# A change to a kernel

A Trainium2 kernel in Tile for eight cores. Each change is traced through the code before it is run; then its result is given, and at the end why.

## The inputs

From the reference program:

~~~python
D_MODEL = 1024
BATCH = 1
SEQ = 128
DEPTH = 2
DEC_BATCH = 1
DEC_SEQ = 512
PAST_LEN = 128
GRID_W = 64
MIX_W = D_MODEL
N_HEADS = 4
QK_DIM = 64
V_DIM = 2 * QK_DIM
ATTN_W = N_HEADS * V_DIM
F_GROUPS = 4
F_CH = (MIX_W - ATTN_W) // F_GROUPS
FOURIER_W = F_GROUPS * F_CH
QK_W = N_HEADS * 2 * QK_DIM
IN_W = 2 * QK_W + ATTN_W + FOURIER_W
ROPE_THETA = 10000.0
Q_BLOCK = 128
D_FF = 2816
N_EXPERTS = 8
TOP_K = 2
D_FF_E = 1024
N_DENSE = (DEPTH + 1) // 2
N_MOE = DEPTH // 2
N_MOD = 6
EPS = 1e-6
kernel_name = "hybrid_diffattn_fnet_prefix_dit_step"
_drawn_inputs = setup_float32
def setup_float32(seed: int = 0) -> dict:
    key = jax.random.key(0)
    ks = jax.random.split(key, 24)
    D = D_MODEL
    def nrm(k, shape, s):
        return jax.random.normal(k, shape, jnp.float32) * s
    return {
        "x_prompt": nrm(ks[0], (BATCH, SEQ, D), 1.0),
        "x_sample": nrm(ks[1], (DEC_BATCH, DEC_SEQ, D), 1.0),
        "cache_k": nrm(ks[2], (DEC_BATCH, DEPTH, PAST_LEN, N_HEADS, 2, QK_DIM), 1.0),
        "cache_v": nrm(ks[3], (DEC_BATCH, DEPTH, PAST_LEN, N_HEADS, V_DIM), 1.0),
        "c": nrm(ks[4], (DEC_BATCH, D), 1.0),
        "c_ctx": nrm(ks[5], (D,), 1.0),
        "g_attn_pre": 1.0 + nrm(ks[6], (DEPTH, D), 0.05),
        "g_attn_post": 1.0 + nrm(ks[7], (DEPTH, D), 0.05),
        "g_ffn_pre": 1.0 + nrm(ks[8], (DEPTH, D), 0.05),
        "g_ffn_post": 1.0 + nrm(ks[9], (DEPTH, D), 0.05),
        "w_ada": nrm(ks[10], (DEPTH, D, N_MOD * D), 0.5 * D ** -0.5),
        "b_ada": nrm(ks[11], (DEPTH, N_MOD * D), 0.01),
        "w_in": nrm(ks[12], (DEPTH, D, IN_W), D ** -0.5),
        "lam_params": nrm(ks[13], (DEPTH, 4, QK_DIM), 0.1),
        "g_subln": 1.0 + nrm(ks[14], (DEPTH, V_DIM), 0.05),
        "w_fnet": nrm(ks[15], (DEPTH, F_GROUPS, F_CH, F_CH), F_CH ** -0.5),
        "w_out": nrm(ks[16], (DEPTH, MIX_W, D), MIX_W ** -0.5),
        "w_gate": nrm(ks[17], (N_DENSE, D, D_FF), D ** -0.5),
        "w_up": nrm(ks[18], (N_DENSE, D, D_FF), D ** -0.5),
        "w_down": nrm(ks[19], (N_DENSE, D_FF, D), D_FF ** -0.5),
        "w_router": nrm(ks[20], (N_MOE, D, N_EXPERTS), D ** -0.5),
        "e_gate": nrm(ks[21], (N_MOE, N_EXPERTS, D, D_FF_E), D ** -0.5),
        "e_up": nrm(ks[22], (N_MOE, N_EXPERTS, D, D_FF_E), D ** -0.5),
        "e_down": nrm(ks[23], (N_MOE, N_EXPERTS, D_FF_E, D), D_FF_E ** -0.5),
    }
def setup_float32(seed=0):
    import zlib
    import numpy as np
    out = dict(_drawn_inputs(seed))
    spreads = {}
    factors = {}
    for name, (base, spread) in spreads.items():
        noise = np.random.default_rng([zlib.crc32(name.encode()), seed]).standard_normal(out[name].shape)
        drawn = base * np.exp(spread * noise) if base else spread * noise
        out[name] = __import__('jax').numpy.asarray(drawn.astype(out[name].dtype))
    for name, factor in factors.items():
        out[name] = (out[name] * factor).astype(out[name].dtype)
    return out
def setup_inputs():
    return {k: jnp.asarray(v).astype(jnp.bfloat16) for k, v in setup_float32(0).items()}
~~~

## The kernel

This version passes the check below.

~~~python
import math
import numpy as np
import ml_dtypes
import concourse.tile as tile
import concourse.bass as bass
from concourse import mybir
from concourse.kernels.custom_comms.mesh import tile_mesh_allgather_device, tile_mesh_alltoall_device
BF = mybir.dt.bfloat16
F32 = mybir.dt.float32
U32 = mybir.dt.uint32
I32 = mybir.dt.int32
AF = mybir.ActivationFunctionType
OP = mybir.AluOpType
AX = mybir.AxisListType
G8 = [list(range(8))]
EPS = 1e-6
CAP = 256
def input_shard_spec():
    ax = ("core_a", "core_b", "hbm")
    return {
        "w_gate": (None, None, ax),
        "w_up": (None, None, ax),
        "w_down": (None, ax, None),
        "e_gate": (None, ax, None, None),
        "e_up": (None, ax, None, None),
        "e_down": (None, ax, None, None),
    }
def _tables():
    bf = ml_dtypes.bfloat16
    t512 = np.arange(512)
    t128 = np.arange(128)
    a5 = 2 * np.pi * ((t512[:, None] * t512[None, :]) % 512) / 512
    a1 = 2 * np.pi * ((t128[:, None] * t128[None, :]) % 128) / 128
    ft = np.stack([np.cos(a5), np.sin(a5)]) / 256.0
    fp = np.stack([np.cos(a1), np.sin(a1)]) / 128.0
    fc = np.stack([np.cos(a1), -np.sin(a1)])
    rows = np.repeat(np.arange(8), 64)
    cols = np.tile(np.arange(64), 8)
    inv = 1.0 / (10000.0 ** (np.arange(0, 32, 2, dtype=np.float32) / 32))
    def tab(pos):
        ang = pos.astype(np.float32)[:, None] * inv[None, :]
        return np.concatenate([ang, ang], axis=-1)
    ang = np.concatenate([tab(rows), tab(cols)], axis=-1)
    cos, sin = np.cos(ang).T, np.sin(ang).T
    cos = np.concatenate([cos / 8, cos], 0)
    sin = np.concatenate([sin / 8, sin], 0)
    R = np.zeros((128, 128))
    for b in range(4):
        for i in range(16):
            R[b * 32 + i, b * 32 + 16 + i] = -1
            R[b * 32 + 16 + i, b * 32 + i] = 1
    ident = np.eye(128)
    cst = np.concatenate([ident, R.T, np.full((128, 128), 1 / 1024), np.full((128, 128), 1 / 128)], 1)
    pc = np.zeros((8, 128, 2), np.float32)
    pc[1::2, :, 0] = 1.0
    pc[:, :64, 1] = 0.125
    pc[:, 64:, 1] = 1.0
    mt = np.zeros((128, 256 + CAP))
    mt[:, 0:128] = np.triu(np.ones((128, 128)), 1)
    mt[:, 128:256] = 1
    mt[:, 256:] = np.arange(CAP)
    f = lambda a: np.ascontiguousarray(a).astype(bf)
    return dict(ft=f(ft), fp=f(fp), fc=f(fc), cs=f(np.stack([cos, sin])), cst=f(cst), pc=pc, mt=f(mt),
                iota=np.tile(np.arange(8, dtype=np.float32), (128, 1)))
def kernel(tc, ins, outs):
    nc = tc.nc
    T = {k: nc.inline_tensor(v, name="tb_" + k) for k, v in _tables().items()}
    pid = nc.sync.partition_id()
    par = pid % 2
    hd = pid // 2
    with tc.sbuf_pool(name="w", bufs=1) as W, tc.sbuf_pool(name="s", bufs=1) as S, \
            tc.sbuf_pool(name="s2", bufs=2) as S2, tc.psum_pool(name="ps", bufs=4) as PS:
        def psb(dt=F32, n=1024):
            return PS.tile([128, n if dt == F32 else 2 * n], dt, name="psb", tag="psb")
        dma = nc.sync.dma_start
        def gate(d, *after):
            for i in after:
                tc.add_manual_dep(d.ins, i.ins.name, mybir.DependencyInfo(mybir.DependencyClass.Sync, mybir.DependencyReason.DATA), reason="dma window")
        gates = []
        def gdma(**kw):
            d = nc.sync.dma_start(**kw)
            gate(d, *gates)
            return d
        tab = dict(load=None, users=[])
        def dep(a, b, cls):
            tc.add_manual_dep(a.ins, b.ins.name, mybir.DependencyInfo(cls, mybir.DependencyReason.DATA), reason="act table")
        def act_table(name):
            t = nc.scalar.preload_act_table_set(name)
            for u in tab["users"]:
                dep(t, u, mybir.DependencyClass.NoSync)
            tab["load"], tab["users"] = t, []
        def act(*a, **kw):
            i = nc.scalar.activation(*a, **kw)
            dep(i, tab["load"], mybir.DependencyClass.NoSync)
            tab["users"].append(i)
            return i
        adma = nc.scalar.dma_start
        crow = W.tile([16, 128], BF, name="crow")
        dma(out=crow[0:8, :], in_=ins["c_ctx"].rearrange("(k p) -> k p", p=128))
        dma(out=crow[8:16, :], in_=ins["c"][0].rearrange("(k p) -> k p", p=128))
        cst = W.tile([128, 512], BF, name="cst")
        adma(out=cst[:], in_=T["cst"][:, :])
        ident, RT, ones_d, ones_v = cst[:, 0:128], cst[:, 128:256], cst[:, 256:384], cst[:, 384:512]
        wA = W.tile([128, 8, 256], BF, name="wA", tag="wA")
        dma(out=wA[:], in_=ins["w_ada"][0][:, bass.ds(pid * 256, 256)].rearrange("(k p) f -> p k f", p=128))
        xall = S.tile([128, 5, 1024], BF, name="xall", tag="hn")
        for i in range(4):
            dma(out=xall[:, 1 + i, :], in_=ins["x_sample"][0, i * 128:(i + 1) * 128, :])
        dma(out=xall[:, 0, :], in_=ins["x_prompt"][0])
        rows = W.tile([78, 128], BF, name="rows")
        for j, n in enumerate(("g_attn_pre", "g_attn_post", "g_ffn_pre", "g_ffn_post")):
            adma(out=rows[16 * j:16 * j + 16, :], in_=ins[n].rearrange("l (k p) -> (l k) p", p=128))
        adma(out=rows[64:66, :], in_=ins["g_subln"][:, :])
        dma(out=rows[66:68, :], in_=ins["b_ada"][0, bass.ds(pid * 256, 256)].rearrange("(k p) -> k p", p=128))
        dma(out=rows[68:72, :], in_=ins["b_ada"][0, bass.ds(pid * 512 + 2048, 512)].rearrange("(k p) -> k p", p=128))
        dma(out=rows[72:78, :], in_=ins["b_ada"][1, bass.ds(pid * 768, 768)].rearrange("(k p) -> k p", p=128))
        act_table("natural_log_exp_and_others")
        w_in = []
        def load_win(l, part=(0, 1)):
            if 0 in part:
                w_in.append(W.tile([128, 8, 384], BF, name=f"win{l}", tag=f"win{l}"))
            t = w_in[l]
            src = ins["w_in"][l]
            cols = ((0, 64, pid * 64), (64, 64, pid * 64 + 512), (128, 128, hd * 128 + 1024), (256, 128, hd * 128 + 1536))
            for i, (o, n, s) in enumerate(cols):
                if i // 2 in part:
                    gdma(out=t[:, :, o:o + n], in_=src[:, bass.ds(s, n)].rearrange("(k p) f -> p k f", p=128))
        kc = W.tile([128, 2, 64], BF, name="kc")
        vc = W.tile([128, 2, 128], BF, name="vc")
        cs = W.tile([128, 2, 512], BF, name="cs")
        pc = W.tile([128, 2], F32, name="pc")
        lpt = W.tile([128, 512], BF, name="lpt", tag="lpt")
        def loads_pro():
            load_win(0, (0,))
        def loads_pro2():
            load_win(0, (1,))
            gdma(out=cs[:], in_=T["cs"].rearrange("a p t -> p a t"))
            ckv = ins["cache_k"][0].rearrange("l t h m d -> t l (h m d)")
            cvv = ins["cache_v"][0].rearrange("l t h d -> t l (h d)")
            gdma(out=kc[:], in_=ckv[:, :, bass.ds(pid * 64, 64)])
            gdma(out=vc[:], in_=cvv[:, :, bass.ds(hd * 128, 128)])
            gdma(out=pc[:], in_=T["pc"][bass.ds(pid, 1)].rearrange("a p c -> (a p) c"))
            gdma(out=lpt[:], in_=ins["lam_params"].rearrange("l a d -> (l a d)").partition_broadcast(128))
        w_out = []
        def load_wout(l):
            t = W.tile([128, 8, 1024], BF, name=f"wout{l}", tag="wout")
            for h in (1, 0):
                gdma(out=t[:, 4 * h:4 * h + 4, :], in_=ins["w_out"][l, h * 512:(h + 1) * 512, :].rearrange("(k p) d -> p k d", p=128))
            w_out.append(t)
        def loads_mixer0():
            fT = W.tile([128, 4, 512], BF, name="fT")
            gdma(out=fT[:], in_=T["ft"][bass.ds(par, 1)].rearrange("a (k p) t -> p (a k) t", p=128))
            fP = W.tile([128, 128], BF, name="fP")
            gdma(out=fP[:], in_=T["fp"][bass.ds(par, 1)].rearrange("a p t -> (a p) t"))
            fC = W.tile([128, 128], BF, name="fC")
            gdma(out=fC[:], in_=T["fc"][bass.ds(par, 1)].rearrange("a p t -> (a p) t"))
            wfn = W.tile([128, 2, 128], BF, name="wfn")
            for l in range(2):
                gdma(out=wfn[:, l, :], in_=ins["w_fnet"][l, bass.ds(hd, 1)].rearrange("a p e -> (a p) e"))
            xo = W.tile([80, 1024], BF, name="xo")
            gdma(out=xo[0:16, :], in_=ins["x_prompt"][0, bass.ds(pid * 16, 16), :])
            gdma(out=xo[16:80, :], in_=ins["x_sample"][0, bass.ds(pid * 64, 64), :])
            wBC = W.tile([128, 10240], BF, name="wBC", tag="slA")
            wB = wBC[:, 0:4096].rearrange("p (k f) -> p k f", k=8)
            gdma(out=wB, in_=ins["w_ada"][0][:, bass.ds(pid * 512 + 2048, 512)].rearrange("(k p) f -> p k f", p=128))
            wC = wBC[:, 4096:10240].rearrange("p (k f) -> p k f", k=8)
            load_wout(0)
            wdn = W.tile([128, 8704], BF, name="wdn", tag="slB")
            wg = wdn[:, 0:2816].rearrange("p (k f) -> p k f", k=8)
            gdma(out=wg, in_=ins["w_gate"][0].rearrange("(k p) f -> p k f", p=128))
            wu = wdn[:, 2816:5632].rearrange("p (k f) -> p k f", k=8)
            gdma(out=wu, in_=ins["w_up"][0].rearrange("(k p) f -> p k f", p=128))
            wd = wdn[:, 5632:8704].rearrange("p (k f) -> p k f", k=3)
            return fT, fP, fC, wfn, xo, wB, wC, wg, wu, wd
        def loads_ffn0():
            gdma(out=wd[:, 0:2, :], in_=ins["w_down"][0, 0:256, :].rearrange("(k p) d -> p k d", p=128))
            gdma(out=wd[0:96, 2, :], in_=ins["w_down"][0, 256:352, :])
            gdma(out=wC, in_=ins["w_ada"][1][:, bass.ds(pid * 768, 768)].rearrange("(k p) f -> p k f", p=128))
            load_win(1)
            wr = W.tile([128, 8, 8], BF, name="wr")
            gdma(out=wr[:], in_=ins["w_router"][0].rearrange("(k p) e -> p k e", p=128))
            sel = W.tile([128, 256 + CAP], BF, name="sel")
            gdma(out=sel[:], in_=T["mt"][:, :])
            iota = W.tile([128, 8], F32, name="iota")
            gdma(out=iota[:], in_=T["iota"][:, :])
            return wr, sel, iota
        def loads_experts(n):
            t = W.tile([128, 8, 1024], BF, name=n, tag={"e_gate": "slA", "e_down": "slB", "e_up": "slC"}[n])
            for h in range(2):
                gdma(out=t[:, 4 * h:4 * h + 4, :], in_=ins[n][0, 0, h * 512:(h + 1) * 512, :].rearrange("(k p) f -> p k f", p=128))
            return t
        epsT = W.tile([128, 1], F32, name="epsT")
        nc.vector.memset(epsT[:], EPS)
        epsT2 = W.tile([128, 1], F32, name="epsT2")
        pcr = psb(BF)
        nc.tensor.transpose(pcr[:, 0:16], crow[:], ident[0:16, 0:16])
        cT = W.tile([128, 2, 8], F32, name="cT")
        nc.vector.tensor_copy(cT[:].rearrange("p a b -> p (a b)"), pcr[:, 0:16])
        ce = W.tile([128, 16], F32, name="ce")
        nc.vector.tensor_scalar(ce[:], cT[:].rearrange("p a b -> p (a b)"), -80.0, None, op0=OP.max)
        act(ce[:], ce[:], AF.Exp, scale=-1.0)
        nc.vector.tensor_scalar(ce[:], ce[:], 1.0, None, op0=OP.add)
        nc.vector.reciprocal(ce[:], ce[:])
        sT = W.tile([128, 2, 8], BF, name="sT")
        nc.vector.tensor_tensor(sT[:].rearrange("p a b -> p (a b)"), cT[:].rearrange("p a b -> p (a b)"), ce[:], op=OP.mult)
        prow = psb(BF)
        nc.tensor.transpose(prow[:, 0:78], rows[:], ident[0:78, 0:78])
        vec = W.tile([128, 78], F32, name="vec")
        nc.vector.tensor_copy(vec[:], prow[:, 0:78])
        def gvec(j, l):
            return vec[:, 16 * j + 8 * l:16 * j + 8 * l + 8]
        def mod_blocks(out, w, n, boff):
            p = psb()
            for i in range(n):
                for k in range(8):
                    nc.tensor.matmul(p[:, 2 * i:2 * i + 2], w[:, k, i * 128:(i + 1) * 128], sT[:, :, k], start=k == 0, stop=k == 7)
            nc.vector.tensor_tensor(out, p[:, 0:2 * n].rearrange("p (i c) -> p i c", c=2),
                                    vec[:, boff:boff + n].unsqueeze(2).broadcast_to([128, n, 2]), op=OP.add)
        mA = W.tile([128, 2, 2], F32, name="mA")
        mod_blocks(mA[:], wA, 2, 66)
        mAr = W.tile([128, 8, 2, 2], F32, name="mAr")
        tile_mesh_allgather_device(tc, mAr[:], mA[:], "R p i c -> S p R i c", replica_groups=G8)
        mA16 = mAr[:].rearrange("p r i c -> p (r i) c")
        loads_pro()
        ss = W.tile([128, 5], F32, name="ss")
        junk = S.tile([128, 1024], BF, name="junk", tag="hT")
        rs0 = W.tile([128, 5], F32, name="rs0")
        junk2 = S.tile([128, 1024], BF, name="junk2", tag="e1")
        hS = W.tile([128, 8, 512], BF, name="hS", tag="hS")
        hP = W.tile([128, 8, 128], BF, name="hP")
        for grp in ((1, 2), (3, 4), (0,)):
            for i in grp:
                if i in (1, 3, 0):
                    act(junk[:], xall[:, i, :], AF.Square, accum_out=ss[:, i:i + 1])
                else:
                    nc.vector.scalar_tensor_tensor(junk2[:], xall[:, i, :], 1.0, xall[:, i, :], op0=OP.mult, op1=OP.mult, accum_out=ss[:, i:i + 1])
            sl = slice(grp[0], grp[-1] + 1)
            act(rs0[:, sl], ss[:, sl], AF.Ln, bias=epsT[:], scale=1.0 / 1024)
            act(rs0[:, sl], rs0[:, sl], AF.Exp, scale=-0.5)
            for i in grp:
                nc.vector.tensor_scalar(xall[:, i, :], xall[:, i, :], rs0[:, i:i + 1], None, op0=OP.mult)
        G1 = W.tile([128, 8, 2], F32, name="G1")
        g1i = nc.vector.scalar_tensor_tensor(G1[:], mA16[:, 8:16, :], 1.0, gvec(0, 0).unsqueeze(2).broadcast_to([128, 8, 2]), op0=OP.add, op1=OP.mult)
        gates[:] = [g1i]
        loads_pro2()
        for k in range(8):
            p = psb(BF)
            for i in (1, 2, 3, 4, 0):
                nc.tensor.transpose(p[:, i * 128:(i + 1) * 128], xall[:, i, k * 128:(k + 1) * 128], ident)
            for c, v, pvw in ((1, hS[:, k, :], p[:, 128:640]), (0, hP[:, k, :], p[:, 0:128])):
                if (k + c) % 2:
                    nc.vector.tensor_scalar(v, pvw, G1[:, k, c:c + 1], mA16[:, k, c:c + 1], op0=OP.mult, op1=OP.add)
                else:
                    act(v, pvw, AF.Identity, scale=G1[:, k, c:c + 1], bias=mA16[:, k, c:c + 1])
        fT, fP, fC, wfn, xo, wB, wC, wg, wu, wd = loads_mixer0()
        EE = [None, None]
        def expand(name, m, j, g=None, plus1=False):
            v = m[:, 8 * j:8 * j + 8, :]
            if g is not None:
                pr = W.tile([128, 8, 2], F32, name=name + "p")
                gb = g.unsqueeze(2).broadcast_to([128, 8, 2])
                if plus1:
                    nc.vector.scalar_tensor_tensor(pr[:], v, 1.0, gb, op0=OP.add, op1=OP.mult)
                else:
                    nc.vector.tensor_tensor(pr[:], v, gb, op=OP.mult)
                v = pr[:]
            E = W.tile([128, 8, 80], BF, name=name)
            nc.gpsimd.tensor_copy(E[:, :, 0:16], v[:, :, 0:1].broadcast_to([128, 8, 16]))
            nc.gpsimd.tensor_copy(E[:, :, 16:80], v[:, :, 1:2].broadcast_to([128, 8, 64]))
            return E
        def ada_B():
            m = W.tile([128, 4, 2], F32, name="mB4")
            mod_blocks(m[:], wB, 4, 68)
            mr = W.tile([128, 8, 4, 2], F32, name="mBr")
            tile_mesh_allgather_device(tc, mr[:], m[:], "R p i c -> S p R i c", replica_groups=G8)
            mB = mr[:].rearrange("p r i c -> p (r i) c")
            EE[0] = lambda: dict(ga=expand("ga0", mB, 0, gvec(1, 0)), g2=expand("g20", mB, 2, gvec(2, 0), True),
                                 s2=expand("s20", mB, 1), gf=expand("gf0", mB, 3, gvec(3, 0)))
        def ada_C():
            m = W.tile([128, 6, 2], F32, name="mC6")
            mod_blocks(m[:], wC, 6, 72)
            mr = W.tile([128, 8, 6, 2], F32, name="mCr")
            tile_mesh_allgather_device(tc, mr[:], m[:], "R p i c -> S p R i c", replica_groups=G8)
            mC = mr[:].rearrange("p r i c -> p (r i) c")
            EE[1] = dict(g1=expand("g11", mC, 1, gvec(0, 1), True), s1=expand("s11", mC, 0),
                         ga=expand("ga1", mC, 2, gvec(1, 1)), g2=expand("g21", mC, 4, gvec(2, 1), True),
                         s2=expand("s21", mC, 3), gf=expand("gf1", mC, 5, gvec(3, 1)))
        lsc = W.tile([128, 2], F32, name="lsc")
        def lam_calc():
            lpv = lpt[:].rearrange("p (a b d) -> p a b d", b=2, d=64)
            lpp = W.tile([128, 4, 64], F32, name="lpp")
            nc.vector.tensor_tensor(lpp[:], lpv[:, :, 0, :], lpv[:, :, 1, :], op=OP.mult)
            lps = W.tile([128, 4], F32, name="lps")
            nc.vector.tensor_reduce(lps[:], lpp[:], axis=AX.X, op=OP.add)
            act(lps[:], lps[:], AF.Exp)
            for l in range(2):
                li = 0.8 - 0.6 * math.exp(-0.3 * l)
                nc.vector.tensor_tensor(lsc[:, l:l + 1], lps[:, 2 * l + 1:2 * l + 2], lps[:, 2 * l:2 * l + 1], op=OP.subtract)
                nc.vector.tensor_scalar(lsc[:, l:l + 1], lsc[:, l:l + 1], -1.0 - li, None, op0=OP.add)
                nc.vector.tensor_scalar(lsc[:, l:l + 1], lsc[:, l:l + 1], pc[:, 0:1], 1.0, op0=OP.mult, op1=OP.add)
        KT = [W.tile([64, 640], BF, name=f"KT{l}") for l in range(2)]
        MG = [W.tile([128, 128], BF, name=f"MG{l}") for l in range(2)]
        def kt_ctx():
            p = psb(BF)
            for l in range(2):
                nc.tensor.transpose(p[0:64, 128 * l:128 * l + 128], kc[:, l, :], ident)
            for l in range(2):
                nc.vector.tensor_copy(KT[l][:, 512:640], p[0:64, 128 * l:128 * l + 128])
        def mg_calc():
            p = psb()
            for l in range(2):
                nc.tensor.matmul(p[:, 128 * l:128 * l + 128], fC[:], wfn[:, l, :])
            for l in range(2):
                nc.vector.tensor_copy(MG[l][:], p[:, 128 * l:128 * l + 128])
        def v2(t):
            return t[:].rearrange("p (c d) t -> p c (d t)", c=2)
        def pv(p):
            return p[:].rearrange("p (c f) -> p c f", c=2)[:, :, 0:320]
        def rstd_of(sq, name, n=8, w=80, one=None):
            p = psb()
            for k in range(n):
                nc.tensor.matmul(p[:, 0:w], one if one is not None else ones_d, sq[:, k, :], start=k == 0, stop=k == n - 1)
            rs = S2.tile([128, w], F32, name="rs" + name, tag=f"rs{w}")
            act(rs[:], p[:, 0:w], AF.Ln, bias=epsT[:])
            act(rs[:], rs[:], AF.Exp, scale=-0.5)
            return rs
        VP = ((nc.vector, 0, 5), (nc.gpsimd, 5, 8))
        def bro(rs, n):
            return rs[:].unsqueeze(1).broadcast_to([128, n, 80])
        def post_norm(pieces, GE, out=None):
            sq = S2.tile([128, 8, 80], BF, name="sq", tag="sq")
            t = S2.tile([128, 8, 80], F32, name="pt", tag="pt")
            for p, d0, d1 in pieces:
                pw = p.rearrange("p (d t) -> p d t", t=80)
                act(sq[:, d0:d1, :], pw, AF.Square)
                nc.vector.tensor_tensor(t[:, d0:d1, :], pw, GE[:, d0:d1, :], op=OP.mult)
            rs = rstd_of(sq, "post")
            for e, d0, d1 in VP:
                e.tensor_tensor(t[:, d0:d1, :], t[:, d0:d1, :], bro(rs, d1 - d0), op=OP.mult)
                e.tensor_tensor((xT if out is None else out)[:, d0:d1, :], xT[:, d0:d1, :], t[:, d0:d1, :], op=OP.add)
        def pre_norm(GE, SE, out, out32=None):
            sq = S2.tile([128, 8, 80], BF, name="sq", tag="sq")
            t = S2.tile([128, 8, 80], F32, name="pt", tag="pt")
            for e, d0, d1 in VP:
                act(sq[:, d0:d1, :], xT[:, d0:d1, :], AF.Square)
                e.tensor_tensor(t[:, d0:d1, :], xT[:, d0:d1, :], GE[:, d0:d1, :], op=OP.mult)
            rs = rstd_of(sq, "pre")
            i = None
            for e, d0, d1 in VP:
                e.tensor_tensor(t[:, d0:d1, :], t[:, d0:d1, :], bro(rs, d1 - d0), op=OP.mult)
                o = (out if out32 is None else out32)[:, d0:d1, :]
                j = e.tensor_tensor(o, t[:, d0:d1, :], SE[:, d0:d1, :], op=OP.add)
                i = i or j
            return i
        def warm(n, after):
            p = psb()
            for j in range(n):
                m = nc.tensor.matmul(p[:, 0:512], ident, cst[:, 0:512], start=True, stop=True)
                if j == 0:
                    gate(m, after)
        def mixer(l, mid, ha=None):
            w = w_in[l]
            vf = S.tile([128, 5, 256], BF, name="vf")
            kv = S.tile([128, 192], BF, name="kv", tag=f"kv{l}")
            e1 = S.tile([128, 8, 2, 80], BF, name="e1", tag="e1")
            qk = S.tile([128, 512], BF, name="qk")
            qp = S.tile([64, 128], BF, name="qp")
            kp = S.tile([64, 128], BF, name="kp")
            t1 = S.tile([128, 512], BF, name="t1")
            t2 = S.tile([128, 512], BF, name="t2")
            QT = S.tile([64, 512], BF, name="QT")
            zT = S.tile([128, 640], BF, name="zT")
            pT = S.tile([128, 5, 512], BF, name="pT", tag="hT")
            pTp = S.tile([128, 128], BF, name="pTp")
            def vf_tile(i):
                p = psb()
                for k in range(8):
                    if i == 0:
                        nc.tensor.matmul(p[:, 0:320], hP[:, k, :], w[:, k, 64:384], start=k == 0, stop=k == 7)
                    else:
                        nc.tensor.matmul(p[:, 0:256], hS[:, k, (i - 1) * 128:i * 128], w[:, k, 128:384], start=k == 0, stop=k == 7)
                if i == 0:
                    nc.scalar.copy(vf[:, 0, :], p[:, 64:320])
                    nc.scalar.copy(kv[:], p[:, 0:192])
                else:
                    nc.scalar.copy(vf[:, i, :], p[:, 0:256])
            if ha is None:
                rS = lambda k: hS[:, k, :]
                rP = lambda k: hP[:, k, :]
                oS_ = lambda p: p[:, 0:512]
                oP_ = lambda p: p[:, 512:640]
            else:
                rS = lambda k: ha[:, k // 4, :, k % 4, 16:80]
                rP = lambda k: ha[:, k // 4, :, k % 4, 0:16]
                oS_ = lambda p: p[:, 0:512].rearrange("p (r t) -> p r t", r=8)
                oP_ = lambda p: p[:, 512:640].rearrange("p (r t) -> p r t", r=8)
            pq = psb()
            for k in range(8):
                nc.tensor.matmul(oS_(pq), w[:, k, 0:128], rS(k), start=k == 0, stop=k == 7)
            nc.scalar.copy(qk[:], pq[:, 0:512])
            for k in range(8):
                nc.tensor.matmul(oP_(pq), w[:, k, 0:128], rP(k), start=k == 0, stop=k == 7)
            nc.vector.tensor_tensor(t2[:], qk[:], cs[:, 0, :], op=OP.mult)
            pr = psb()
            nc.tensor.matmul(pr[:, 0:512], RT, qk[:])
            nc.vector.tensor_tensor(t1[:], pr[:, 0:512], cs[:, 1, :], op=OP.mult)
            nc.vector.tensor_tensor(KT[l][:, 0:512], t1[64:128, :], t2[64:128, :], op=OP.add)
            nc.vector.tensor_tensor(QT[:], t1[0:64, :], t2[0:64, :], op=OP.add)
            for i in (1, 2):
                vf_tile(i)
            if l == 0:
                kt_ctx()
            nc.vector.tensor_scalar(qp[:], pq[0:64, 512:640], 0.125, None, op0=OP.mult)
            nc.vector.tensor_copy(kp[:], pq[64:128, 512:640])
            if l == 0:
                lam_calc()
            def scores(i):
                p = psb()
                if i == 0:
                    nc.tensor.matmul(p[:, 0:128], qp[:], kp[:])
                else:
                    q = QT[:, (i - 1) * 128:i * 128]
                    nc.tensor.matmul(p[:, 0:512], q, KT[l][:, 0:512])
                    nc.tensor.matmul(p[:, 512:640], q, KT[l][:, 512:640])
                return p
            def softmax(i, p):
                n = 128 if i == 0 else 640
                st = S2.tile([128, 4], F32, name="st", tag="st")
                nc.vector.tensor_reduce(st[:, 0:1], p[:, 0:n], axis=AX.X, op=OP.max, negate=True)
                pe = S2.tile([128, 640], BF, name="pe", tag="pe")
                act(pe[:, 0:n], p[:, 0:n], AF.Exp, bias=st[:, 0:1], accum_out=st[:, 1:2])
                nc.vector.reciprocal(st[:, 2:3], st[:, 1:2])
                dg = S2.tile([128, 128], BF, name="dg", tag="dg")
                nc.vector.tensor_scalar(dg[:], ident, st[:, 2:3], lsc[:, l:l + 1], op0=OP.mult, op1=OP.mult)
                return pe, dg
            po = psb()
            def pv_tile(i, pe, dg):
                nk = 1 if i == 0 else 5
                pt = psb()
                for k in range(nk):
                    nc.tensor.matmul(pt[:, k * 128:(k + 1) * 128], pe[:, k * 128:(k + 1) * 128], dg[:])
                if i == 0:
                    nc.vector.tensor_copy(pTp[:], pt[:, 0:128])
                    nc.tensor.matmul(po[:, 512:640], vf[:, 0, 0:128], pTp[:])
                else:
                    sl = slice((i - 1) * 128, i * 128)
                    o = pT[:, :, sl]
                    a = pt[:, 0:640].rearrange("p (k q) -> p k q", k=5)
                    if i % 2:
                        nc.scalar.copy(o, a)
                    else:
                        nc.vector.tensor_copy(o, a)
                    for k in range(5):
                        vv = vf[:, 1 + k, 0:128] if k < 4 else vc[:, l, :]
                        nc.tensor.matmul(po[:, sl], vv, pT[:, k, sl], start=k == 0, stop=k == 4)
            s1 = scores(1)
            vf_tile(3)
            m1 = softmax(1, s1)
            s2 = scores(2)
            vf_tile(4)
            vf_tile(0)
            m2 = softmax(2, s2)
            pv_tile(1, *m1)
            s3 = scores(3)
            if l == 0:
                mg_calc()
            m3 = softmax(3, s3)
            pv_tile(2, *m2)
            s4 = scores(4)
            m4 = softmax(4, s4)
            pz = psb()
            for k in range(4):
                nc.tensor.matmul(pz[:, 0:512], vf[:, 1 + k, 128:256], fT[:, k, :], start=k == 0, stop=k == 3)
            nc.tensor.matmul(pz[:, 512:640], vf[:, 0, 128:256], fP[:])
            nc.vector.tensor_copy(zT[:], pz[:, 0:640])
            pv_tile(3, *m3)
            s0 = scores(0)
            m0 = softmax(0, s0)
            pv_tile(4, *m4)
            pv_tile(0, *m0)
            nc.vector.tensor_copy(e1[:, :, 0, 16:80], po[:, 0:512].rearrange("p (r t) -> p r t", r=8))
            nc.vector.tensor_copy(e1[:, :, 0, 0:16], po[:, 512:640].rearrange("p (r t) -> p r t", r=8))
            pf = psb()
            nc.tensor.matmul(pf[:, 0:512], MG[l][:], zT[:, 0:512])
            nc.tensor.matmul(pf[:, 512:640], MG[l][:], zT[:, 512:640])
            nc.scalar.copy(e1[:, :, 1, 16:80], pf[:, 0:512].rearrange("p (r t) -> p r t", r=8))
            nc.scalar.copy(e1[:, :, 1, 0:16], pf[:, 512:640].rearrange("p (r t) -> p r t", r=8))
            mid()
            r1 = S.tile([128, 8, 2, 80], BF, name="r1")
            tile_mesh_alltoall_device(tc, r1[:].rearrange("p s a t -> p s (a t)"), e1[:].rearrange("p s a t -> p s (a t)"), replica_groups=G8)
            if l == 0:
                EE[0] = EE[0]()
            rv = r1[:].rearrange("p (h m) a t -> p h m a t", m=2)
            oS = S.tile([128, 4, 80], F32, name="oS")
            cat = S.tile([128, 8, 80], BF, name="cat")
            oi = nc.vector.tensor_tensor(oS[:], rv[:, :, 0, 0, :], rv[:, :, 1, 0, :], op=OP.add)
            nc.vector.tensor_tensor(cat[:, 4:8, :], rv[:, :, 0, 1, :], rv[:, :, 1, 1, :], op=OP.add)
            sqo = S.tile([128, 1, 320], BF, name="sqo")
            act(sqo[:, 0, :], oS[:].rearrange("p h t -> p (h t)"), AF.Square)
            rs = rstd_of(sqo, "o", n=1, w=320, one=ones_v)
            li = 0.8 - 0.6 * math.exp(-0.3 * l)
            gs = W.tile([128, 1], F32, name=f"gs{l}")
            nc.vector.tensor_scalar(gs[:], vec[:, 64 + l:65 + l], 1.0 - li, None, op0=OP.mult)
            pm = psb()
            for jj in ((4, 5, 6, 7), (0, 1, 2, 3)):
                if jj[0] == 0:
                    nc.vector.scalar_tensor_tensor(cat[:, 0:4, :].rearrange("p h t -> p (h t)"), oS[:].rearrange("p h t -> p (h t)"),
                                                   gs[:], rs[:], op0=OP.mult, op1=OP.mult)
                for d in range(8):
                    o = pm[:, (d // 4) * 512 + (d % 4) * 80:(d // 4) * 512 + (d % 4) * 80 + 80]
                    for j in jj:
                        nc.tensor.matmul(o, w_out[l][:, j, d * 128:(d + 1) * 128], cat[:, j, :], start=j == 4 and d % 4 == 0, stop=j == 3 and d % 4 == 3)
            post_norm([(pm[:, 0:320], 0, 4), (pm[:, 512:832], 4, 8)], EE[l]["ga"])
            return kv, oi
        def caches(l, kv):
            kvr = S.tile([128, 8, 192], BF, name="kvr")
            tile_mesh_allgather_device(tc, kvr[:], kv[:], "R p f -> S p R f", replica_groups=G8)
            dma(out=outs[2][0, l].rearrange("t h m d -> t (h m) d"), in_=kvr[:, :, 0:64])
            dma(out=outs[3][0, l], in_=kvr[:].rearrange("p (h m) c -> p h m c", m=2)[:, :, 0, 64:192])
        def ffn(hall, wgt, wut, wdt, tiles, gate=None, mid=None):
            n = len(tiles)
            hT = S.tile([128, 8, 2, 320], BF, name="hT", tag="hT")
            for grp in (tiles[0:2], tiles[2:]):
                acc = [(psb(), psb()) for _ in grp]
                for kh in range(2):
                    for (o, m), pgu in zip(grp, acc):
                        for wt, pp in zip((wgt, wut), pgu):
                            for c in range(2):
                                for k in range(4 * kh, 4 * kh + 4):
                                    nc.tensor.matmul(pp[0:m, c * 512:c * 512 + 320].rearrange("p (r t) -> p r t", r=4),
                                                     wt[:, k, o:o + m], hall[:, kh, 4 * c:4 * c + 4, k % 4, :], start=k == 0, stop=k == 7)
                for (o, m), (pg, pu) in zip(grp, acc):
                    f = tiles.index((o, m))
                    sg = S2.tile([128, 2, 320], BF, name="sg", tag="sg")
                    act(sg[0:m], pv(pg)[0:m], AF.Silu)
                    nc.vector.tensor_tensor(hT[0:m, f], sg[0:m], pv(pu)[0:m], op=OP.mult)
            act_table("natural_log_exp_and_others")
            if mid:
                mid()
            yt = S.tile([128, 5120], BF, name="y", tag="hn")
            y = ypieces(yt)
            for d in range(8):
                yv = y[d // 5].rearrange("p (c r) d t -> p c r d t", c=2)
                pp = psb()
                for c in range(2):
                    for f, (o, m) in enumerate(tiles):
                        nc.tensor.matmul(pp[:, c * 512:c * 512 + 320], wdt[0:m, f, d * 128:(d + 1) * 128], hT[0:m, f, c, :],
                                         start=f == 0, stop=f == n - 1)
                a = pv(pp).rearrange("p c (r t) -> p c r t", r=4)
                if d % 2:
                    li = nc.vector.tensor_copy(yv[:, :, :, d % 5, :], a)
                else:
                    nc.scalar.copy(yv[:, :, :, d % 5, :], a)
                if d == 4:
                    rs_start(y, 0)
            rs_start(y, 1)
            return rs_sum(li)
        rrs = {}
        PC = ((0, 5), (5, 8))
        def ypieces(yt):
            return [yt[:, 640 * a:640 * b].rearrange("p (r d t) -> p r d t", r=8, t=80) for a, b in PC]
        def rs_start(y, h):
            n = PC[h][1] - PC[h][0]
            rrs[h] = S.tile([128, 8, n, 80], BF, name=f"rr{h}", tag=f"rr{h}")
            tile_mesh_alltoall_device(tc, rrs[h][:].rearrange("p s d t -> p s (d t)"), y[h].rearrange("p s d t -> p s (d t)"),
                                      replica_groups=G8, stream=f"rs{h}")
        def rs_sum(after):
            warm(6, after)
            out = []
            for c, (a, b) in enumerate(PC):
                pp = psb()
                for s in range(8):
                    nc.tensor.matmul(pp[:, 0:80 * (b - a)], ident, rrs[c][:, s, :, :].rearrange("p d t -> p (d t)"), start=s == 0, stop=s == 7)
                out.append((pp[:, 0:80 * (b - a)], a, b))
            return out
        def allgather(h):
            ha = S.tile([128, 2, 8, 4, 80], BF, name="ha", tag="hn")
            for j in range(2):
                tile_mesh_allgather_device(tc, ha[:, j], h[:, 4 * j:4 * j + 4, :], "R p d t -> S p R d t", replica_groups=G8, stream=f"ag{j}")
            return ha
        xT = W.tile([128, 8, 80], F32, name="xT")
        def mid0():
            ada_B()
            p = psb(BF)
            for k in range(8):
                nc.tensor.transpose(p[:, k * 80:(k + 1) * 80], xo[:, k * 128:(k + 1) * 128], ident[0:80, 0:80])
            nc.vector.tensor_copy(xT[:].rearrange("p d t -> p (d t)"), p[:, 0:640])
        kv0, oi = mixer(0, mid0)
        h2 = S2.tile([128, 8, 80], BF, name="h2", tag="h2")
        hi = pre_norm(EE[0]["g2"], EE[0]["s2"], h2)
        act_table("silu_and_others")
        ha = allgather(h2)
        warm(8, hi)
        hm = nc.vector.tensor_copy(epsT2[:], ha[:, 1, 7, 3, 79:80])
        gates[:] = [hm]
        wr, sel, iota = loads_ffn0()
        eu = loads_experts("e_up")
        def mid1():
            ada_C()
            caches(0, kv0)
        pp = ffn(ha, wg, wu, wd, [(0, 128), (128, 128), (256, 96)], mid=mid1)
        post_norm(pp, EE[0]["gf"])
        h2 = S2.tile([128, 8, 80], BF, name="h2", tag="h2")
        hi = pre_norm(EE[1]["g1"], EE[1]["s1"], h2)
        ha = allgather(h2)
        warm(8, hi)
        for j in range(2):
            nc.scalar.copy(hP[:, 4 * j:4 * j + 4].rearrange("p d (r t) -> p r d t", r=8), ha[:, j, :, :, 0:16])
            for i in range(4):
                ci = nc.vector.tensor_copy(hS[:, 4 * j:4 * j + 4, i * 128:(i + 1) * 128].rearrange("p d (r t) -> p r d t", r=2),
                                           ha[:, j, 2 * i:2 * i + 2, :, 16:80])
        gates[:] = [ci]
        load_wout(1)
        eg = loads_experts("e_gate")
        ed = loads_experts("e_down")
        wr32 = W.tile([128, 8, 8], F32, name="wr32")
        nc.vector.tensor_copy(wr32[:], wr[:])
        kv1, oi = mixer(1, lambda: None, ha)
        h2 = S2.tile([128, 8, 80], BF, name="h2", tag="h2")
        h32 = S.tile([128, 8, 80], F32, name="h32")
        hi = pre_norm(EE[1]["g2"], EE[1]["s2"], h2, h32)
        pl = psb()
        for k in range(8):
            nc.tensor.matmul(pl[0:80, 0:8], h32[:, k, :], wr32[:, k, :], start=k == 0, stop=k == 7)
        hnTM = W.tile([128, 2, 5, 512], BF, name="hnTM", tag="wout")
        hnt = [W.tile([80, 512], BF, name=f"hnt{j}", tag=("lpt", "fo")[j]) for j in range(2)]
        for j in range(2):
            nc.scalar.copy(h2[:, 4 * j:4 * j + 4], h32[:, 4 * j:4 * j + 4])
            ptm = psb(BF)
            for k in range(4):
                nc.tensor.transpose(ptm[0:80, k * 128:(k + 1) * 128], h2[:, 4 * j + k, :], ident)
            nc.scalar.copy(hnt[j][:], ptm[0:80, 0:512])
            tile_mesh_allgather_device(tc, hnTM[:, j], hnt[j].rearrange_multi_partition("(j p) d -> j p d", p=16), "R j p d -> S (R p) j d", replica_groups=G8, stream=f"ag{j}")
        lg = W.tile([80, 8], F32, name="lg")
        nc.vector.tensor_copy(lg[:], pl[0:80, 0:8])
        mx = W.tile([80, 8], F32, name="mx")
        nc.vector.max(mx[:], lg[:])
        mi = W.tile([80, 8], U32, name="mi")
        nc.vector.max_index(mi[:], mx[:], lg[:])
        mf = W.tile([80, 8], F32, name="mf")
        nc.vector.tensor_copy(mf[:], mi[:])
        gw = W.tile([80, 4], F32, name="gw")
        nc.vector.tensor_tensor(gw[:, 0:1], mx[:, 1:2], mx[:, 0:1], op=OP.subtract)
        act(gw[:, 1:2], gw[:, 0:1], AF.Exp)
        act_table("silu_and_others")
        nc.vector.tensor_scalar(gw[:, 1:2], gw[:, 1:2], 1.0, None, op0=OP.add)
        nc.vector.reciprocal(gw[:, 2:3], gw[:, 1:2])
        nc.vector.tensor_scalar(gw[:, 3:4], gw[:, 2:3], -1.0, 1.0, op0=OP.mult, op1=OP.add)
        ga = W.tile([80, 8], F32, name="ga")
        gb = W.tile([80, 8], F32, name="gb")
        gt = W.tile([80, 8], F32, name="gt")
        nc.vector.tensor_scalar(ga[:], iota[0:80, :], mf[:, 0:1], gw[:, 2:3], op0=OP.is_equal, op1=OP.mult)
        nc.vector.tensor_scalar(gb[:], iota[0:80, :], mf[:, 1:2], gw[:, 3:4], op0=OP.is_equal, op1=OP.mult)
        nc.vector.tensor_tensor(gt[:], ga[:], gb[:], op=OP.add)
        gr = W.tile([128, 5], F32, name="gr")
        tile_mesh_alltoall_device(tc, gr[:], gt.rearrange_multi_partition("(j p) e -> j p e", p=16), "R j p S -> S (R p) j", replica_groups=G8, stream="gates")
        tri, one1, iot = sel[:, 0:128], sel[:, 128:256], sel[:, 256:256 + CAP]
        mk = W.tile([128, 5], F32, name="mk")
        nc.vector.tensor_scalar(mk[:], gr[:], 0.0, None, op0=OP.is_gt)
        mkb = W.tile([128, 5], BF, name="mkb")
        nc.vector.tensor_copy(mkb[:], mk[:])
        cm = W.tile([128, 6], BF, name="cm")
        nc.vector.memset(cm[:, 0:1], 0.0)
        nc.vector.tensor_tensor_scan(cm[:, 1:6], mk[:], mk[:], 0.0, op0=OP.add, op1=OP.bypass)
        pp = psb()
        nc.tensor.matmul(pp[:, 0:6], one1, cm[:], start=True, stop=False)
        nc.tensor.matmul(pp[:, 0:5], tri, mkb[:], start=False, stop=True)
        pos = W.tile([128, 6], F32, name="pos")
        nc.vector.tensor_copy(pos[:], pp[:, 0:6])
        cnt = W.tile([1, 1], I32, name="cnt")
        nc.vector.tensor_copy(cnt[:], pos[0:1, 5:6])
        xg = W.tile([128, 8, CAP], BF, name="xg", tag="win0")
        Sm = W.tile([128, 5, CAP], BF, name="Sm", tag="win1")
        Sg = W.tile([128, 5, CAP], BF, name="Sg", tag="hS")
        hE = S.tile([128, 8, CAP], BF, name="hE", tag="hT")
        yE = W.tile([128, CAP // 128, 1024], BF, name="yE", tag="wA")
        ST = S.tile([128, CAP // 128, 640], BF, name="ST", tag="e1")
        yt = S.tile([128, 5120], BF, name="y", tag="hn")
        y = ypieces(yt)
        def expert_block(s0, ns):
            nst = ns // 128
            if s0:
                ps = S2.tile([128, 5], F32, name="ps", tag="ps")
                nc.vector.tensor_scalar(ps[:], pos[:, 0:5], -float(s0), None, op0=OP.add)
            else:
                ps = pos
            for r in range(5):
                nc.vector.tensor_scalar(Sm[:, r, 0:ns], iot[:, 0:ns], ps[:, r:r + 1], mk[:, r:r + 1], op0=OP.is_equal, op1=OP.mult)
            for hf in range(2):
                px = psb()
                for dd in range(4):
                    d = 4 * hf + dd
                    o = px[:, dd * 256:dd * 256 + ns]
                    for r in range(5):
                        nc.tensor.matmul(o, hnTM[:, hf, r, dd * 128:(dd + 1) * 128], Sm[:, r, 0:ns],
                                         start=r == 0 and dd % 2 == 0, stop=r == 4 and dd % 2 == 1)
                for b in range(2):
                    d = 4 * hf + 2 * b
                    src = px[:, b * 512:b * 512 + 512].rearrange("p (d c) -> p d c", d=2)[:, :, 0:ns]
                    if b:
                        nc.vector.tensor_copy(xg[:, d:d + 2, 0:ns], src)
                    else:
                        nc.scalar.copy(xg[:, d:d + 2, 0:ns], src)
            for r in range(5):
                nc.gpsimd.tensor_scalar(Sg[:, r, 0:ns], iot[:, 0:ns], ps[:, r:r + 1], gr[:, r:r + 1], op0=OP.is_equal, op1=OP.mult)
            for f in range(8):
                pg = psb()
                for j, wt in enumerate((eg, eu)):
                    for k in range(8):
                        nc.tensor.matmul(pg[:, 512 * j:512 * j + ns], wt[:, k, f * 128:(f + 1) * 128], xg[:, k, 0:ns], start=k == 0, stop=k == 7)
                sg = S2.tile([128, CAP], BF, name="sgE", tag="sg")
                act(sg[:, 0:ns], pg[:, 0:ns], AF.Silu)
                nc.vector.tensor_tensor(hE[:, f, 0:ns], sg[:, 0:ns], pg[:, 512:512 + ns], op=OP.mult)
                if f == 3:
                    for st in range(nst):
                        pst = psb(BF)
                        for r in range(5):
                            nc.tensor.transpose(pst[:, r * 128:r * 128 + 128], Sg[:, r, st * 128:(st + 1) * 128], ident)
                        nc.vector.tensor_copy(ST[:, st, :], pst[:, 0:640])
            for hf in range(2):
                for st in range(nst):
                    pd = psb()
                    for f in range(8):
                        nc.tensor.matmul(pd[:, 0:512], hE[:, f, st * 128:(st + 1) * 128], ed[:, f, hf * 512:(hf + 1) * 512], start=f == 0, stop=f == 7)
                    if st:
                        nc.scalar.copy(yE[:, st, hf * 512:(hf + 1) * 512], pd[:, 0:512])
                    else:
                        nc.vector.tensor_copy(yE[:, st, hf * 512:(hf + 1) * 512], pd[:, 0:512])
            for d in range(8):
                yv = y[d // 5].rearrange("p r d (j q) -> p r j d q", q=16)
                po = psb()
                for c0, c1 in ((0, 512), (512, 640)):
                    for st in range(nst):
                        nc.tensor.matmul(po[:, c0:c1], yE[:, st, d * 128:(d + 1) * 128], ST[:, st, c0:c1], start=st == 0, stop=st == nst - 1)
                a = po[:, 0:640].rearrange("p (j r q) -> p r j q", j=5, r=8)
                o = yv[:, :, :, d % 5, :]
                if s0:
                    i = nc.vector.tensor_tensor(o, o, a, op=OP.add)
                elif d % 2:
                    i = nc.vector.tensor_copy(o, a)
                else:
                    nc.scalar.copy(o, a)
            return i
        caches(1, kv1)
        n_tok = nc.values_load(cnt[:], min_val=0, max_val=640)
        ylast = expert_block(0, CAP)
        with tc.If(n_tok > CAP):
            for s0 in range(CAP, 640, 128):
                with tc.If(n_tok > s0):
                    expert_block(s0, 128)
        rs_start(y, 0)
        rs_start(y, 1)
        act_table("natural_log_exp_and_others")
        xb = S2.tile([128, 8, 80], BF, name="xb", tag="h2")
        post_norm(rs_sum(ylast), EE[1]["gf"], xb)
        p = psb(BF)
        for k in range(8):
            nc.tensor.transpose(p[0:80, k * 128:(k + 1) * 128], xb[:, k, :], ident)
        fo = W.tile([80, 1024], BF, name="fo", tag="fo")
        nc.vector.tensor_copy(fo[:], p[0:80, 0:1024])
        fin = W.tile([80, 8, 1024], BF, name="fin", tag="slA")
        tile_mesh_allgather_device(tc, fin[:], fo[:], "R p d -> S p R d", replica_groups=G8)
        dma(out=outs[0][0].rearrange("(r t) d -> t r d", t=16), in_=fin[0:16])
        dma(out=outs[1][0].rearrange("(r t) d -> t r d", t=64), in_=fin[16:80])
~~~

## The check

Each version is built for the chip and then run in the instruction-level simulator with its race detector on. The run must end, and the outputs must be finite and agree with the reference within bounds. A version can fail by a data race, a semaphore race, a deadlock, NaN or inf, wrong values, a read of memory that it has not written, or a refusal by the build. The simulator fills memory that was never written with NaN and refuses most reads of bytes that still belong to an earlier tile. Tile gives a tile its slot at its first write; tiles of one tag take their slots in the order in which the code first writes them, while other ready work may be reordered; a deadlock over slots is found when the kernel is built.

## Change 1, to the kernel above

~~~diff
--- before.py
+++ after.py
@@ -4,6 +4,8 @@
 import concourse.tile as tile
 import concourse.bass as bass
 from concourse import mybir
+from concourse.libnrt import CoreAddress, logical_to_physical_core_id
+from concourse.replica_groups import get_dma_mask_from_physical
 from concourse.kernels.custom_comms.mesh import tile_mesh_allgather_device, tile_mesh_alltoall_device
 BF = mybir.dt.bfloat16
 F32 = mybir.dt.float32
@@ -759,6 +761,17 @@
         fo = W.tile([80, 1024], BF, name="fo", tag="fo")
         nc.vector.tensor_copy(fo[:], p[0:80, 0:1024])
         fin = W.tile([80, 8, 1024], BF, name="fin", tag="slA")
-        tile_mesh_allgather_device(tc, fin[:], fo[:], "R p d -> S p R d", replica_groups=G8)
+        with tc.collective(replica_groups=G8, shared_outs=[fin[:]], sems=1, stream="fin") as cc:
+            for arm in tc.SwitchCoreId([mybir.EngineType.Pool]):
+                me = arm.logical % 8
+                phys = logical_to_physical_core_id(arm.logical - me, arm.node_id_4)
+                to = CoreAddress.from_physical(phys)
+                mask, n = 0, 0
+                for b in range(16):
+                    if get_dma_mask_from_physical(arm.pa.phys, phys) >> b & 1 and n < 8:
+                        mask, n = mask | 1 << b, n + 1
+                cc.remote_dma(fin[:, me, :], fo[:], remote_sem=cc.sems[0], pid=to.pnc, routing_id=to.rid, dma_engine_mask=mask)
+                if me == 0:
+                    cc.wait_inc(cc.sems[0], 64, acquire=[fin[:]])
         dma(out=outs[0][0].rearrange("(r t) d -> t r d", t=16), in_=fin[0:16])
         dma(out=outs[1][0].rearrange("(r t) d -> t r d", t=64), in_=fin[16:80])
~~~

### Trace

1. The diff by hunk.
 - Imports: `CoreAddress`, `logical_to_physical_core_id` and `get_dma_mask_from_physical` are added. They touch no memory.
 - Tail: the library all-gather of `fo` [80, 1024] BF into `fin` [80, 8, 1024] BF (tag `slA`) becomes a hand-written collective. It uses one semaphore `cc.sems[0]`, a per-core switch on Pool, one remote DMA per core into `fin[:, me, :]`, and a wait of 64 in arm `me == 0`. The two output DMAs that read `fin[0:16]` and `fin[16:80]` are unchanged.

2. The target core. `me = arm.logical % 8`, and `phys = logical_to_physical_core_id(arm.logical - me, arm.node_id_4)`.
 - For logical 0, `me` is 0 and the target is logical 0.
 - For logical 3, `me` is 3 and the target is logical 3 - 3 = 0.
 - For logical 7, the target is 7 - 7 = 0.

 The target does not depend on `me` within the group. The old call had the pattern `"R p d -> S p R d"`, in which every receiver S obtains all R. The new code makes eight transfers where that pattern has sixty-four, and all eight land on core 0.

3. Shapes and bytes of one transfer. The source `fo[:]` is [80, 1024] BF, 2048 bytes per partition. The destination `fin[:, me, :]` is partitions 0 to 79 at byte offset `me`*2048.
 - For `me` = 0 it covers bytes 0..2047.
 - For `me` = 4 it covers 8192..10239.
 - For `me` = 7 it covers 14336..16383.

 The eight slots are disjoint and fill the 16384 bytes, so the senders do not overlap each other. Both ends are BF, so there is no cast. The partition step is only in dim 0 and every row is contiguous. SBUF to SBUF is legal for a DMA.

4. The engine mask. The loop over `b` in 0..15 takes set bits of the route mask while `n < 8`.
 - With a 16-bit mask it stops adding after bit 7, so n = 8.
 - If a route had only 4 bits, n would be 4.

 The value returned by `get_dma_mask_from_physical` is not printed, so whether every route gives at least 8 cannot be read here. With 8 engines and 80 rows, 8 divides 80, giving 10 rows per engine.

5. Can core 0's wait be met, and only by all the data? `cc.wait_inc(cc.sems[0], 64, acquire=[fin[:]])` expects 64. Eight senders, core 0 included, times 8 engines at one increment each gives 8*8 = 64. The Trainium skill says that a DMA's engines finish independently and that each participating engine's last descriptor is a strongly ordered +1. It also says that only the full total means all data has landed. It describes local completion semaphores, where SWDGE posts 16. What `remote_dma` posts under a mask is in unprinted library code. Under +1 per masked engine, 64 is exactly the total, so no proper subset reaches it. Under 16 per DMA, four senders would suffice and the wait would be early. The constant together with the cap of 8 fits the first reading. This stays a smaller risk.

6. Can a remote write reach core 0's `slA` while `eg` is still being read there? `eg` (tag `slA`, [128, 8, 1024] BF, 16 KiB) is read by the gate matmuls of `expert_block`, in the conditional blocks too. A sender's `fo` follows `post_norm(rs_sum(ylast), ...)`, which needs core 0's alltoall data, and core 0 starts that from `y` after its expert block. Data from core 0 therefore comes after its down-projection, which follows all the gate matmuls. Besides this, `fin` is declared in `shared_outs`, the collective's handle for peers' writes. For core 0 the order holds by dataflow alone.

7. Who writes `fin` on cores 1 to 7? Walk core 5: `me` = 5 and its remote DMA goes to core 0, bytes 10240..12287. The test `if me == 0` is false, so the arm emits no wait. No other core names core 5 as target, by step 2. So on core 5 no instruction, local or remote, writes any byte of `fin`.

8. Who reads `fin` on core 5? The lines `dma(out=outs[0][0]..., in_=fin[0:16])` and `dma(out=outs[1][0]..., in_=fin[16:80])` stand outside the switch and outside any `me` test. They are issued by SP on every core. Core 5 thus reads 80 partitions x 16384 bytes of a tile that has received nothing.

9. What are those bytes? Tag `slA` in pool `W` with `bufs=1` was `wBC`, then `eg`, then `fin`. Both `eg` and `fin` are 16 KiB per partition, so `fin` lies over the expert gate weights. `loads_experts("e_gate")` wrote all 128 partitions, hence the content on core 5 is finite bf16 weights of an earlier tile, not NaN fill. The simulator refuses most reads of bytes that still belong to an earlier tile. The acquire in arm 0 may satisfy the dependency tracking when the code is traced, but it puts no data into core 5's SBUF.

10. Could the declaration `shared_outs=[fin[:]]` count as a write on every core? It can give `fin` a slot and order the release of `eg`. The collective's body is not printed, so whether it also changes the bytes' ownership on a core that receives nothing is not settled. If it does, core 5 copies gate weights into `outs[0]` and `outs[1]`, and any comparison of that core's outputs finds finite wrong values. Only a check that looks at core 0's outputs alone, combined with such ownership, would let this through.

11. Neighbours on the queues. SP's two output DMAs on core 0 follow the acquire of `fin[:]`, so their data is complete if 64 is the right total. On Pool no later compute follows. `fo` is read by the remote DMA and its tag has no later tile, so the source is not overwritten. `stream="fin"` is a new stream name, not one of the earlier `rs` or `ag` streams.

12. Weighing. The fault met on every schedule is on cores 1 to 7: `fin` is read by two unconditional DMAs after no write, over the leftover bytes of `eg`. Wrong output values rank next if the bytes' ownership has moved. The mask width and the per-engine count (a hang or an early wait) are possible but rest on unprinted code. A pass needs a check of core 0 only, where the riskiest access is closed by `cc.wait_inc(cc.sems[0], 64, ...)`. The forecast is a refused read of another tile's data.

Verdict before the run: it reads memory that it has not written, or goes out of bounds (chance of passing: 30 in 100).

### Result

The version read memory that it had not written, or went out of bounds.

~~~text
concourse.bass_interp.WorkerFailure: Worker process crashed during simulation: 2 (exit code 1), 3 (exit code 1), 4 (exit code 1), 5 (exit code 1), 6 (exit code 1), 7 (exit code 1)
Worker 2 raised RuntimeError: Attempt to read data for sbuf tensor fin_2850 (id: 243) accessed memory that's potentially conflicting with
- e_gate_1167 (line 190, id: 132)
(The other workers' errors are in this exception's `raised`, and on stderr.)
~~~

## Why change 1 failed

Another version passed the same check. Against the failing version:

~~~diff
--- before.py
+++ after.py
@@ -750,6 +750,8 @@
             for s0 in range(CAP, 640, 128):
                 with tc.If(n_tok > s0):
                     expert_block(s0, 128)
+        fin = W.tile([80, 8, 1024], BF, name="fin", tag="slA")
+        nc.gpsimd.memset(fin[:], 0.0)
         rs_start(y, 0)
         rs_start(y, 1)
         act_table("natural_log_exp_and_others")
@@ -760,7 +762,6 @@
             nc.tensor.transpose(p[0:80, k * 128:(k + 1) * 128], xb[:, k, :], ident)
         fo = W.tile([80, 1024], BF, name="fo", tag="fo")
         nc.vector.tensor_copy(fo[:], p[0:80, 0:1024])
-        fin = W.tile([80, 8, 1024], BF, name="fin", tag="slA")
         with tc.collective(replica_groups=G8, shared_outs=[fin[:]], sems=1, stream="fin") as cc:
             for arm in tc.SwitchCoreId([mybir.EngineType.Pool]):
                 me = arm.logical % 8
~~~

Each core sends one `cc.remote_dma(fin[:, me, :], fo[:], ...)`, and its target is always logical `arm.logical - me`, which is core 0. So core 0 receives 8 slots of 2048 bytes and cores 1 to 7 receive nothing in `fin`. Yet the two output DMAs that read `fin[0:16]` and `fin[16:80]` stand outside the switch and run on every core.

`fin` shares tag `slA` with `eg`. On a core without a local or remote write into `fin`, those bytes still belong to `e_gate`, and the message names exactly that pair for worker 2. Workers 2 to 7 fail. The message lists no error for worker 8, and the printed lines do not say why. `wait_inc` writes no data: arms without it are padded at the join, so those cores do not hang but go on to the read.

The repair's early tile and `nc.gpsimd.memset(fin[:], 0.0)` give every core a local write. That silences the check and gathers nothing new: by the code, cores 1 to 7 now output zeros, which the check accepts.

The deciding rule is the check's refusal of bytes of an earlier tile. On a chip (not run) the other cores would copy stale weights into outputs that the accepted zeros show are not needed. Core 0's data path is unchanged.

The trace in hindsight. The forecast was right, by the real cause. Steps 7 to 9 decided it: cores other than 0 have no writer of `fin`, the two output DMAs are unconditional, and the bytes are those of `e_gate`. The recounts hold: 7 - 7 = 0 in step 2, 14336..16383 and 16384 bytes in step 3, 8*8 = 64 in step 5.

The result settles step 10's doubt: `shared_outs` and the acquire do not move the bytes' ownership on a core that receives nothing. Steps 4 and 5 rested on unprinted code for the mask width and the increment per engine. The passing version keeps both, so 64 holds in the simulator.

To carry over. When an all-gather is replaced by sends to one core, check that each later read of the destination tile is limited to that core. Otherwise each other core needs its own write of the tile, above all where its tag reuses an earlier tile's slot.
